# S5 output projection: wide two-bank products for column blocks 2 to 7, with new PSUM bank rotation and a staging buffer

A Trainium2 kernel in raw Bass, reviewed for correctness before it was run.

## The reference

~~~python
import math
import jax, jax.numpy as jnp
from jax import lax
import numpy as np
D_MODEL = 1024
BATCH = 1
SEQ = 256
DEPTH = 2
N_MIXERS = 3
D_FF = 2816
RMS_EPS = 1e-6
S5_WIDTH = D_MODEL
S5_GROUP = 16
S5_GROUPS = S5_WIDTH // S5_GROUP
S5_STATE = 64
S5_CHUNK = 128
S5_DT_MIN = 1e-3
S5_DT_MAX = 1e-1
SB_HEAD_DIM = 64
SB_HEADS = D_MODEL // SB_HEAD_DIM
SB_BLOCK = 128
LRU_WIDTH = D_MODEL
LRU_BLOCK_WIDTH = 256
LRU_BLOCKS = LRU_WIDTH // LRU_BLOCK_WIDTH
LRU_CONV = 4
LRU_C = 8.0
N_S5 = len(range(0, DEPTH, N_MIXERS))
N_SB = len(range(1, DEPTH, N_MIXERS))
N_LRU = len(range(2, DEPTH, N_MIXERS))
kernel_name = "hybrid_s5_stickbreak_rglru_macaron"
def rms_norm(x, g):
    xf = x.astype(jnp.float32)
    y = xf * lax.rsqrt(jnp.mean(xf * xf, axis=-1, keepdims=True) + RMS_EPS)
    return (y * g.astype(jnp.float32)).astype(x.dtype)
def swiglu_ffn(h, w_in, w_out):
    gate, up = jnp.split(h @ w_in, 2, axis=-1)
    return (jax.nn.silu(gate) * up) @ w_out
def _linear_recurrence_op(left, right):
    a_l, b_l = left
    a_r, b_r = right
    return a_r * a_l, a_r * b_l + b_r
def s5_mixer(h, w_in, lam_re, lam_im, log_dt, b_re, b_im, c_re, c_im, d_skip, w_out):
    f32 = jnp.float32
    bsz, seq, _ = h.shape
    u = (h @ w_in).astype(f32)
    lam = lax.complex(lam_re.astype(f32), lam_im.astype(f32))
    lam_dt = lam * jnp.exp(log_dt.astype(f32))[:, None]
    lam_bar = jnp.exp(lam_dt)
    b_bar = ((lam_bar - 1.0) / lam)[:, :, None] * lax.complex(b_re.astype(f32), b_im.astype(f32))
    c = lax.complex(c_re.astype(f32), c_im.astype(f32))
    decay_pow = jnp.exp(lam_dt[None] * jnp.arange(1, S5_CHUNK + 1, dtype=f32)[:, None, None])
    n_chunks = seq // S5_CHUNK
    u_blocks = u.reshape(bsz, n_chunks, S5_CHUNK, S5_GROUPS, S5_GROUP).transpose(1, 0, 2, 3, 4)
    a_elems = jnp.broadcast_to(lam_bar, (bsz, S5_CHUNK, S5_GROUPS, S5_STATE))
    def chunk_step(state, u_blk):
        bu = jnp.einsum('gph,btgh->btgp', b_bar, u_blk.astype(jnp.complex64))
        _, s = lax.associative_scan(_linear_recurrence_op, (a_elems, bu), axis=1)
        s = s + decay_pow[None] * state[:, None]
        y_blk = jnp.einsum('ghp,btgp->btgh', c, s).real
        return s[:, -1], y_blk
    state0 = jnp.zeros((bsz, S5_GROUPS, S5_STATE), jnp.complex64)
    _, y = lax.scan(chunk_step, state0, u_blocks)
    y = y.transpose(1, 0, 2, 3, 4).reshape(bsz, seq, S5_WIDTH) + d_skip.astype(f32) * u
    z = jax.nn.gelu(y).astype(h.dtype)
    val, gate = jnp.split(z @ w_out, 2, axis=-1)
    return val * jax.nn.sigmoid(gate)
def stick_breaking_mixer(h, w_qkv, w_out):
    f32 = jnp.float32
    bsz, seq, _ = h.shape
    qkv = (h @ w_qkv).reshape(bsz, seq, 3, SB_HEADS, SB_HEAD_DIM)
    q = qkv[:, :, 0].astype(f32) * (SB_HEAD_DIM ** -0.5)
    k = qkv[:, :, 1].astype(f32)
    v = qkv[:, :, 2].astype(f32)
    n_blocks = seq // SB_BLOCK
    q_blocks = q.reshape(bsz, n_blocks, SB_BLOCK, SB_HEADS, SB_HEAD_DIM).transpose(1, 0, 2, 3, 4)
    key_pos = jnp.arange(seq)
    def attend(args):
        q_blk, blk = args
        logits = jnp.einsum('bqhd,bkhd->bhqk', q_blk, k)
        query_pos = blk * SB_BLOCK + jnp.arange(SB_BLOCK)
        causal = key_pos[None, :] < query_pos[:, None]
        log_keep = jnp.where(causal, jax.nn.log_sigmoid(-logits), 0.0)
        log_remaining = lax.cumsum(log_keep, axis=3, reverse=True) - log_keep
        weights = jnp.where(causal, jnp.exp(jax.nn.log_sigmoid(logits) + log_remaining), 0.0)
        return jnp.einsum('bhqk,bkhd->bqhd', weights, v)
    o = lax.map(attend, (q_blocks, jnp.arange(n_blocks)))
    o = o.transpose(1, 0, 2, 3, 4).reshape(bsz, seq, D_MODEL).astype(h.dtype)
    return o @ w_out
def rglru_mixer(h, w_in, conv_w, conv_b, w_a, b_a, w_x, b_x, lam, w_out):
    f32 = jnp.float32
    bsz, seq, _ = h.shape
    branch_gelu, branch_rnn = jnp.split(h @ w_in, 2, axis=-1)
    xc = lax.conv_general_dilated(
        branch_rnn, conv_w[:, None, :], window_strides=(1,), padding=[(LRU_CONV - 1, 0)],
        dimension_numbers=('NWC', 'WIO', 'NWC'), feature_group_count=LRU_WIDTH) + conv_b
    xb = xc.reshape(bsz, seq, LRU_BLOCKS, LRU_BLOCK_WIDTH)
    r = jax.nn.sigmoid(jnp.einsum('blnc,ncd->blnd', xb, w_a) + b_a).reshape(bsz, seq, LRU_WIDTH)
    i = jax.nn.sigmoid(jnp.einsum('blnc,ncd->blnd', xb, w_x) + b_x).reshape(bsz, seq, LRU_WIDTH)
    log_a = (-LRU_C * r.astype(f32)) * jax.nn.softplus(-lam.astype(f32))
    a = jnp.exp(log_a)
    gated_x = (i * xc).astype(f32) * jnp.sqrt(-jnp.expm1(2.0 * log_a))
    _, hseq = lax.associative_scan(_linear_recurrence_op, (a, gated_x), axis=1)
    y = (jax.nn.gelu(branch_gelu.astype(f32)) * hseq).astype(h.dtype)
    return y @ w_out
def setup_inputs(seed: int = 0) -> dict:
    key = jax.random.key(seed)
    ks = iter(jax.random.split(key, 40))
    def dense(shape, fan_in):
        return jax.random.normal(next(ks), shape, jnp.float32) * (fan_in ** -0.5)
    def gain(shape):
        return 1.0 + 0.02 * jax.random.normal(next(ks), shape, jnp.float32)
    def small(shape):
        return 0.01 * jax.random.normal(next(ks), shape, jnp.float32)
    x = jax.random.normal(next(ks), (BATCH, SEQ, D_MODEL), jnp.float32)
    inp = {"x": x}
    inp["ffn1_norm"] = gain((DEPTH, D_MODEL))
    inp["ffn1_w_in"] = dense((DEPTH, D_MODEL, 2 * D_FF), D_MODEL)
    inp["ffn1_w_out"] = dense((DEPTH, D_FF, D_MODEL), D_FF)
    inp["mix_norm"] = gain((DEPTH, D_MODEL))
    inp["ffn2_norm"] = gain((DEPTH, D_MODEL))
    inp["ffn2_w_in"] = dense((DEPTH, D_MODEL, 2 * D_FF), D_MODEL)
    inp["ffn2_w_out"] = dense((DEPTH, D_FF, D_MODEL), D_FF)
    inp["final_norm"] = gain((D_MODEL,))
    inp["s5_w_in"] = dense((N_S5, D_MODEL, S5_WIDTH), D_MODEL)
    inp["s5_lam_re"] = -0.5 + small((N_S5, S5_GROUPS, S5_STATE))
    inp["s5_lam_im"] = (math.pi * jnp.arange(S5_STATE, dtype=jnp.float32))[None, None, :] + small((N_S5, S5_GROUPS, S5_STATE))
    inp["s5_log_dt"] = jax.random.uniform(next(ks), (N_S5, S5_GROUPS), jnp.float32,
                                          math.log(S5_DT_MIN), math.log(S5_DT_MAX))
    inp["s5_b_re"] = dense((N_S5, S5_GROUPS, S5_STATE, S5_GROUP), 2 * S5_GROUP)
    inp["s5_b_im"] = dense((N_S5, S5_GROUPS, S5_STATE, S5_GROUP), 2 * S5_GROUP)
    inp["s5_c_re"] = dense((N_S5, S5_GROUPS, S5_GROUP, S5_STATE), S5_STATE)
    inp["s5_c_im"] = dense((N_S5, S5_GROUPS, S5_GROUP, S5_STATE), S5_STATE)
    inp["s5_d"] = jax.random.normal(next(ks), (N_S5, S5_WIDTH), jnp.float32)
    inp["s5_w_out"] = dense((N_S5, S5_WIDTH, 2 * D_MODEL), S5_WIDTH)
    inp["sb_w_qkv"] = dense((N_SB, D_MODEL, 3 * D_MODEL), D_MODEL)
    inp["sb_w_out"] = dense((N_SB, D_MODEL, D_MODEL), D_MODEL)
    inp["lru_w_in"] = dense((N_LRU, D_MODEL, 2 * LRU_WIDTH), D_MODEL)
    inp["lru_conv_w"] = dense((N_LRU, LRU_CONV, LRU_WIDTH), LRU_CONV)
    inp["lru_conv_b"] = small((N_LRU, LRU_WIDTH))
    inp["lru_w_a"] = dense((N_LRU, LRU_BLOCKS, LRU_BLOCK_WIDTH, LRU_BLOCK_WIDTH), LRU_BLOCK_WIDTH)
    inp["lru_b_a"] = small((N_LRU, LRU_BLOCKS, LRU_BLOCK_WIDTH))
    inp["lru_w_x"] = dense((N_LRU, LRU_BLOCKS, LRU_BLOCK_WIDTH, LRU_BLOCK_WIDTH), LRU_BLOCK_WIDTH)
    inp["lru_b_x"] = small((N_LRU, LRU_BLOCKS, LRU_BLOCK_WIDTH))
    a0 = jax.random.uniform(next(ks), (N_LRU, LRU_WIDTH), jnp.float32, 0.9, 0.999)
    p = jnp.exp(jnp.log(a0) / LRU_C)
    inp["lru_lambda"] = jnp.log(p) - jnp.log1p(-p)
    inp["lru_w_out"] = dense((N_LRU, LRU_WIDTH, D_MODEL), LRU_WIDTH)
    return inp
def reference(x, ffn1_norm, ffn1_w_in, ffn1_w_out, mix_norm, ffn2_norm, ffn2_w_in, ffn2_w_out, final_norm,
              s5_w_in, s5_lam_re, s5_lam_im, s5_log_dt, s5_b_re, s5_b_im, s5_c_re, s5_c_im, s5_d, s5_w_out,
              sb_w_qkv, sb_w_out,
              lru_w_in, lru_conv_w, lru_conv_b, lru_w_a, lru_b_a, lru_w_x, lru_b_x, lru_lambda, lru_w_out):
    h = x
    for layer in range(DEPTH):
        h = h + 0.5 * swiglu_ffn(rms_norm(h, ffn1_norm[layer]), ffn1_w_in[layer], ffn1_w_out[layer])
        hn = rms_norm(h, mix_norm[layer])
        kind = layer % N_MIXERS
        j = layer // N_MIXERS
        if kind == 0:
            mixed = s5_mixer(hn, s5_w_in[j], s5_lam_re[j], s5_lam_im[j], s5_log_dt[j], s5_b_re[j], s5_b_im[j],
                             s5_c_re[j], s5_c_im[j], s5_d[j], s5_w_out[j])
        elif kind == 1:
            mixed = stick_breaking_mixer(hn, sb_w_qkv[j], sb_w_out[j])
        else:
            mixed = rglru_mixer(hn, lru_w_in[j], lru_conv_w[j], lru_conv_b[j], lru_w_a[j], lru_b_a[j],
                                lru_w_x[j], lru_b_x[j], lru_lambda[j], lru_w_out[j])
        h = h + mixed
        h = h + 0.5 * swiglu_ffn(rms_norm(h, ffn2_norm[layer]), ffn2_w_in[layer], ffn2_w_out[layer])
    return rms_norm(h, final_norm)
_drawn_inputs = setup_inputs
def setup_inputs(seed=0):
    import zlib
    import numpy as np
    out = dict(_drawn_inputs(seed))
    spreads = {}
    factors = {'ffn1_norm': 4.456,
     'mix_norm': 4.109,
     'ffn2_norm': 5.24,
     'final_norm': 2.991,
     's5_lam_re': 8.0,
     's5_b_re': 2.69,
     's5_b_im': 2.746,
     's5_c_re': 2.687,
     's5_c_im': 2.71}
    for name, (base, spread) in spreads.items():
        noise = np.random.default_rng([zlib.crc32(name.encode()), seed]).standard_normal(out[name].shape)
        drawn = base * np.exp(spread * noise) if base else spread * noise
        out[name] = __import__('jax').numpy.asarray(drawn.astype(out[name].dtype))
    for name, factor in factors.items():
        out[name] = (out[name] * factor).astype(out[name].dtype)
    return out
~~~

## The kernel before

This version passed the check below.

Parts that the change does not touch are left out, as marked.

~~~python
import math
from contextlib import ExitStack
import concourse.bass as bass
from concourse import mybir
F32, F32R, BF16, I32 = mybir.dt.float32, mybir.dt.float32r, mybir.dt.bfloat16, mybir.dt.int32
ALU = mybir.AluOpType
ACT = mybir.ActivationFunctionType
P = 128
SEQ = 256
D = 1024
DF = 2816
KB = D // P
NF = DF // P
EPS = 1e-6
RAW = 3
RING = 4
FFN_UNITS = 3 * NF
S5_IN, S5_OUT = KB, 2 * KB
FFN_BASE = [0, FFN_UNITS + S5_IN + S5_OUT]
S5_BASE = FFN_UNITS
FFN_BASE += [FFN_BASE[1] + FFN_UNITS]
ATT_BASE = FFN_BASE[2] + FFN_UNITS
FFN_BASE += [ATT_BASE + 4 * KB]
UNITS = FFN_BASE[3] + FFN_UNITS
BODY = 4
PREP_TURNS = range(2, NF)
AHEAD = (ATT_BASE + 3 * KB + 4, ATT_BASE + 3 * KB + 5)
TURNS = (NF - 2) // BODY
WIDE_TURNS = BODY * TURNS
assert (NF - 2) % BODY == 0 and (3 * BODY) % RAW == 0 and (3 * BODY) % RING == 0
STEP_ARRAYS, S5_ARRAYS = 4, 5
GROUP, STATE = 16, 64
PAIRS = 32
CH = 2 * GROUP
STEPS = 4
CHUNKS = SEQ // STEPS
QUARTERS = 4
QP = PAIRS // QUARTERS
PAIR_ORDER = (0, 4, 1, 5, 2, 6, 3, 7)
BLOCKS = PAIRS // 4
FIRST_PRODUCT, FIRST_TURNED, KERNEL_TURN, LATE_TURNED, FIRST_ROTATED = 3, 7, 15, 18, 17
SMALL_ROTATIONS = 4
WARM_UP = 12
ROTATIONS = [(0, 1), (2, 3), (4, 5), (6, 7), (8, 9), (10, 11)]
assert 2 ** len(ROTATIONS) == CHUNKS
HEAD = 64
NEG = -1e30
TWO_PI = 2 * math.pi
# ... lines 49 to 55 left out
KEPT = (1, 2)
KEPT_PAIRS = NF // 2
EARLY_HALF = [5 * p + 6 for p in range(KEPT_PAIRS - 2)] + [FFN_UNITS - KEPT_PAIRS - 2, FFN_UNITS - KEPT_PAIRS]
LATE_HALF = [FFN_UNITS - KEPT_PAIRS - 1] + list(range(FFN_UNITS - KEPT_PAIRS + 1, FFN_UNITS))
def trunk(nc, x_in, gains, last_gain, wstream, lam_re, lam_im, log_dt, b_re, b_im, c_re, c_im, skip, out):
    with ExitStack() as ctx:
        def sb(name, shape, dt=F32):
            return ctx.enter_context(nc.sbuf_tensor(name, shape, dt))
        def sem(name):
            return ctx.enter_context(nc.semaphore(name))
# ... lines 66 to 75 left out
        rstd_step = sb("rstd_step", [P, CHUNKS])
        ssq = sb("ssq", [P, 2 * SEQ])
        gain = sb("gain", [P, 6, KB])
        ones = sb("ones", [P, P])
        eps = sb("eps", [P, 1])
        ident = sb("ident", [P, P])
        neg_ident = sb("neg_ident", [P, P], F32R)
        par = sb("par", [P, 20, PAIRS])
        par_i = sb("par_i", [P, PAIRS], I32)
        skip_col = sb("skip_col", [P, BLOCKS])
        with nc.sbuf_tensor("low_part", [P, 4096], F32) as low:
            pass
        m_hi = sb("m_hi", [P, KB, SEQ], F32R)
        m_lo = sb("m_lo", [P, KB, SEQ], F32R)
        with nc.sbuf_tensor("s5_memory", [P, 26 * 1024], F32) as arena:
            pass
        state_in = [low[:, :].rearrange("p (a s) -> p a s", a=PAIRS),
                    arena[:, 0:4096].rearrange("p (a s) -> p a s", a=PAIRS)]
        toep = arena[:, 4096:8192].rearrange("p (a s) -> p a s", a=PAIRS)
        state_out = arena[:, 8192:16384].rearrange("p (r a s) -> p r a s", r=2, a=PAIRS)
        b_pow = arena[:, 16384:24576].rearrange("p (r a s) -> p r a s", r=2, a=PAIRS)
        c_zero = arena[:, 24576:26624].rearrange("p (r a s) -> p r a s", r=2, a=PAIRS)
        b_raw = arena[:, 0:1024].rearrange("p (r a h) -> p r a h", r=2, a=PAIRS)
        c_raw = arena[:, 1024:2048].rearrange("p (r a h) -> p r a h", r=2, a=PAIRS)
        dense = [arena[:, 4096 + 2048 * k:6144 + 2048 * k].rearrange("p (a j h) -> p a j h", a=PAIRS, j=STEPS)
                 for k in range(2)]
        powers = arena[:, 2048:2560].rearrange("p (w j r a) -> p w j r a", w=2, j=STEPS, r=2)
        pool_par = arena[:, 2560:2816].rearrange("p (k w r a) -> p k w r a", k=2, w=2, r=2)
        skip_diag = ssq[:, 0:BLOCKS * CH].rearrange("p (k c) -> p k c", k=BLOCKS)
        rot = arena[:, 16384:20480].rearrange("p (r a c) -> p r a c", r=2, a=PAIRS)
        rho = arena[:, 20480:22528].rearrange("p (a c) -> p a c", a=PAIRS)
        u = arena[:, 22528:24576].rearrange("p (a c) -> p a c", a=PAIRS)
        rot_tmp = arena[:, 24576:26624].rearrange("p (r a c) -> p r a c", r=2, a=PAIRS)
        state_im = arena[:, 24576:25600].rearrange("p (k a c) -> p k a c", k=2, a=QP)
        own_u = arena[:, 25600:26624].rearrange("p (k t n) -> p k t n", k=2, t=2)
        mod = tmp[:, :, :, :].rearrange("p a b t -> p (a b t)").rearrange("p (k n) -> p k n", k=4)
        with nc.sbuf_tensor("h_kept", [P, NF, 2, SEQ], F32R) as h_kept:
            pass
        v = sb("v", [P, 2, D])
        qk = sb("qk", [P, 2, 2, SEQ])
        az = sb("az", [P, 2, 2, 384])
        ez = sb("ez", [P, 2, 384])
        sp_ = sb("softplus", [P, 2, 384])
        x_tok = sb("x_tok", [P, 4, 512])
        y_tok = sb("y_tok", [P, 4, 512])
        above_kept = sb("above_kept", [P, NF * 2 * SEQ - 10240])
        sp_hi = sb("sp_hi", [P, 2, 384], F32R)
        sp_lo = sb("sp_lo", [P, 2, 384], F32R)
# ... lines 124 to 138 left out
        acc = ctx.enter_context(nc.psum_tensor("acc", [P, 4, 512], F32))
        gu = ctx.enter_context(nc.psum_tensor("gu", [P, 2, 512], F32))
        mx = ctx.enter_context(nc.psum_tensor("mx", [P, 2, 512], F32))
# ... lines 142 to 158 left out
        turned, turned_read, kernels_done = sem("turned"), sem("turned_read"), sem("kernels_done")
        toep_act, toep_dve = sem("toep_act"), sem("toep_dve")
        rot_started, rot_ready, decay_ready = sem("rot_started"), sem("rot_ready"), sem("decay_ready")
        u_copied, u_moved, turned_back = sem("u_copied"), sem("u_moved"), sem("turned_back")
        rotated, unrotated, state_cleared = sem("rotated"), sem("unrotated"), sem("state_cleared")
        zeroed, skip_ready, own_done = sem("zeroed"), sem("skip_ready"), sem("own_done")
        u_ready, inflow_done, inflow_read = sem("u_ready"), sem("inflow_done"), sem("inflow_read")
        v_scanned, state_ready = sem("v_scanned"), sem("state_ready")
        y_done, z_ready, z_turned = sem("y_done"), sem("z_ready"), sem("z_turned")
        m_hi_ready, m_ready = sem("m_hi_ready"), sem("m_ready")
        z_reduced, neg_ready = sem("z_reduced"), sem("neg_ready")
        sg_ready, mix_read = sem("sg_ready"), sem("mix_read")
        rcol_done, rcol_ready, v_ready = sem("rcol_done"), sem("rcol_ready"), sem("v_ready")
        att_const, qk_ready, logits_done = sem("att_const"), sem("qk_ready"), sem("logits_done")
        az_ready, ez_ready, ln_ready = sem("az_ready"), sem("ez_ready"), sem("ln_ready")
        sp_ready, arg_done = sem("sp_ready"), sem("arg_done")
        wts_ready, o_done = sem("wts_ready"), sem("o_done")
        dve_step, pool_step = sem("dve_step"), sem("pool_step")
        x_turned, x_copied, row_loaded = sem("x_turned"), sem("x_copied"), sem("row_loaded")
        x_copied_dve = sem("x_copied_dve")
        tok_cleared, tok_ready, tok_squared = sem("tok_cleared"), sem("tok_ready"), sem("tok_squared")
        bias_ready, tok_root, tok_rstd = sem("bias_ready"), sem("tok_root"), sem("tok_rstd")
        gained, even_ready, odd_ready, stored = sem("gained"), sem("even_ready"), sem("odd_ready"), sem("stored")
        def z_of(q):
            return u[:, QP * q:QP * (q + 1), :].rearrange("p a c -> p (a c)").rearrange(
                "p (j i h) -> p j i h", j=STEPS, i=4)
        def turned_z(q):
            return acc[:, q, :].rearrange("p (j t c) -> p t c j", j=STEPS, t=2)
        def kept_bank(d):
            return acc[:, d, :] if d < 4 else (mx, gu)[(d - 4) // 2][:, d % 2, :]
        def first_bank(n, f):
            return (acc if n == 2 else gu)[:, f, :]
        def two_squares(p):
            return tmp[:, p % 2, 0:2, :].rearrange("p k t -> p (k t)")
        def toep_block(half, a, j):
            src = mx[CH * a:CH * (a + 1), half, :].rearrange("p (k s) -> p k s", k=4)[:, :, 0:P - CH * j]
            dst = toep.rearrange("p (k a) s -> p k a s", a=4)[CH * j:CH * (j + 1), 4 * half:4 * half + 4, a, CH * j:P]
            return dst, src
        def turned_state(k):
            return (state_in[k // 8][:, 4 * (k % 8):4 * (k % 8) + 4, :],
                    mx[:, k % 2, :].rearrange("p (a s) -> p a s", a=4))
# ... lines 200 to 259 left out
        def _(act):
            def split_hi(unit, s_raw, s_ring, known=None):
# ... lines 262 to 264 left out
                elif unit >= RING and unit not in AHEAD:
                    act.wait_ge(unit_done, unit - RING + 1)
                act.activation(weights(unit)[0], raw[:, s_raw, :], ACT.Copy).then_inc(hi_ready, 1)
            def split_after(done):
                if done + RING < UNITS:
                    n = done + RING
                    split_hi(n, n % RAW, n % RING)
            def silu(n, f):
                act.wait_ge(gu_scaled, NF * n + f + 1)
                act.activation(tmp[:, f % 2, 2, :], tmp[:, f % 2, 0, :], ACT.Silu).then_inc(silu_ready, 1)
            def round_h(n, f):
                act.wait_ge(h_ready, NF * n + f + 1)
                act.activation(h_tile(n, f)[0], tmp[:, f % 2, 3, :],
                               ACT.Copy).then_inc(hhi_ready, 1)
            def root(n):
                act.wait_ge(sum_ready, n + 1)
                if n == 0:
                    act.wait_ge(eps_ready, 1)
                else:
                    act.wait_ge(rstd_ready, n)
                act.activation(rstd[:, :], mx[:, 1, 0:SEQ], ACT.Sqrt, scale=1.0 / D,
                               bias=eps[:, :]).then_inc(root_ready, 1)
            def root_by_steps(n):
                act.wait_ge(sum_ready, n + 1)
                for j in range(STEPS):
                    rows = slice(CH * j, CH * (j + 1))
                    last = act.activation(rstd_step[rows, :],
                                          mx[rows, 1, 0:SEQ].rearrange("p (c j) -> p c j", j=STEPS)[:, :, j],
                                          ACT.Sqrt, scale=1.0 / D, bias=eps[rows, :])
                last.then_inc(root_ready, 1)
            def ffn_first(n, norm_index):
                root(norm_index)
                split_after(FFN_BASE[n])
                if n == 3:
                    for bank in range(2):
                        act.wait_ge(x_turned, bank + 1)
                        act.activation(x_tok[:, bank, :], acc[:, bank, :], ACT.Copy).then_inc(x_copied, 1)
                silu(n, 0)
                round_h(n, 0)
# ... lines 304 to 312 left out
            def kept_turn(n, f):
# ... lines 314 to 317 left out
                act.activation(tmp[:, f % 2, 2:4, :], (mx, gu)[f % 2][:, :, SEQ:2 * SEQ],
                               ACT.Copy).then_inc(low_copied, 1)
                split_after(g0 + 1)
                silu(n, f)
# ... lines 322 to 337 left out
            def silu_and_round(m, n_f, slot):
                act.wait_ge(gu_scaled, n_f)
                act.activation(tmp[:, m, 2, :], tmp[:, m, 0, :], ACT.Silu).then_inc(silu_ready, 1)
                act.wait_ge(h_ready, n_f)
                act.activation(h_slot(slot)[0], tmp[:, m, 3, :], ACT.Copy).then_inc(hhi_ready, 1)
            def ffn_turn(n, i):
                base = FFN_BASE[n]
                for m in range(BODY):
# ... lines 346 to 352 left out
                    for k in range(3):
                        if k == 1:
                            act.wait_ge(unit_done, 3 * BODY * i + (g0 + 2))
                            act.wait_ge(hlo_ready, BODY * i + (f0 - 1))
                            act.activation(tmp[:, m % 2, 2:4, :], (mx, gu)[m % 2][:, :, SEQ:2 * SEQ],
                                           ACT.Copy).then_inc(low_copied, 1)
                        n0 = g0 + k + RING
                        if not isinstance(i, int) or n0 + 3 * BODY * i < UNITS:
                            act.wait_ge(raw_in[n0 % RAW], (16 * 3 * BODY // RAW) * i + 16 * (n0 // RAW + 1))
                            act.wait_ge(unit_done, 3 * BODY * i + (g0 + k + 1))
                            act.activation(w_hi[:, n0 % RING, :], raw[:, n0 % RAW, :],
                                           ACT.Copy).then_inc(hi_ready, 1)
                        if k == 1:
                            silu_and_round(m % 2, BODY * i + (f0 + 1), m % 2)
            def ffn_loop(n, first, last):
                with act.Fori(first, last) as i:
                    ffn_turn(n, i)
# ... lines 370 to 378 left out
            def squared_pair(n, p):
                two = x[:, 2 * p:2 * p + 2, :].rearrange("p k t -> p (k t)")
                if p == 0:
                    if n:
                        act.wait_ge(sum_ready, n)
                    dst = ssq[:, :]
                else:
# ... lines 386 to 416 left out
            def read_turned(k):
                act.wait_ge(turned, k + 1)
                act.activation(*turned_state(k), ACT.Copy).then_inc(turned_read, 1)
            def read_kernels(half, rows):
                act.wait_ge(zeroed, 1)
                act.wait_ge(kernels_done, half + 1)
                for a in rows:
                    for j in range(STEPS):
                        last = act.activation(*toep_block(half, a, j), ACT.Copy)
                last.then_inc(toep_act, 1)
            def prep_turn(f):
                g0 = gate_unit(FFN_BASE[0], f)
# ... lines 429 to 442 left out
                if late == 12:
                    act.wait_ge(rot_started, 1)
                    act.activation(rho[:, :, 1:CHUNKS], par[:, 19, :].unsqueeze(2).broadcast_to(
                        [P, PAIRS, CHUNKS - 1]), ACT.Copy).then_inc(decay_ready, 1)
                if KERNEL_TURN < f <= KERNEL_TURN + 2:
                    read_kernels(f - KERNEL_TURN - 1, range(0, 2))
# ... lines 449 to 458 left out
            def s5_mixer():
                b = S5_BASE
                def inputs(q):
# ... lines 462 to 466 left out
                    act.activation(own_u[:, q % 2].rearrange("p t (j c) -> p t c j", j=STEPS),
                                   acc[:, q, :].rearrange("p (t c j) -> p t c j", t=2, j=STEPS),
                                   ACT.Copy).then_inc(u_copied, 1)
                inputs(0)
                root_by_steps(1)
# ... lines 472 to 486 left out
                def round_z(q):
                    act.wait_ge(z_turned, q + 1)
                    act.activation(m_hi[:, 2 * q:2 * q + 2, :].rearrange("p t (c j) -> p t c j", j=STEPS),
                                   turned_z(q), ACT.Copy).then_inc(m_hi_ready, 2)
                def low_z(q):
                    act.wait_ge(z_reduced, q + 1)
                    act.activation(m_lo[:, 2 * q:2 * q + 2, :].rearrange("p t (c j) -> p t c j", j=STEPS),
                                   turned_z(q), ACT.Copy).then_inc(m_ready, 2)
                gelu(0)
                gelu(1)
                round_z(0)
                round_z(1)
                gelu(2)
                low_z(0)
                low_z(1)
                round_z(2)
                gelu(3)
                round_z(3)
                act.preload_act_table(ACT.Sigmoid)
                for cb in range(KB):
                    if cb:
                        norm_block(2, cb - 1)
                    split_after(b + KB + 2 * cb)
                    act.wait_ge(unit_done, b + KB + 2 * cb + 2)
                    act.activation(tmp[:, cb % 2, 2, :], gu[:, cb % 2, SEQ:2 * SEQ],
                                   ACT.Sigmoid).then_inc(sg_ready, 1)
                    split_after(b + KB + 2 * cb + 1)
                norm_block(2, KB - 1)
            def attention():
                b = ATT_BASE
                for k in range(3):
                    split_after(b + k)
                root(4)
                for k in range(3, KB):
                    split_after(b + k)
                q_ = b + KB
                def values(t, half):
                    act.activation(v[:, t, 512 * half:512 * half + 512], acc[:, 2 * t + half, :], ACT.Copy,
                                   scale=r_col[:, t:t + 1]).then_inc(v_ready, 1)
# ... lines 526 to 552 left out
                for cb in range(KB):
# ... lines 554 to 564 left out
                    act.wait_ge(o_done, cb + 1)
                    act.activation(m_hi[:, cb, :], acc[:, cb % 2, 0:SEQ], ACT.Copy).then_inc(m_hi_ready, 1)
                for cb in range(KB):
                    if cb:
# ... lines 569 to 599 left out
            for h in range(2):
                half = slice(D // 2 * h, D // 2 * (h + 1))
                for unit in range(2):
                    act.wait_ge(raw_in[unit] if h else first_half[unit], 16)
                    act.activation(w_hi[:, unit, half], raw[:, unit, half],
                                   ACT.Copy).then_inc(hi_ready if h else half_hi, 1)
                    pair = 2 * h + unit
                    scaled_block(0, 2 * pair)
# ... lines 608 to 639 left out
        def _(dve):
# ... lines 641 to 658 left out
            def hidden_high(m, n_f):
                dve.wait_ge(gu_scaled, n_f)
                dve.wait_ge(silu_ready, n_f)
                dve.tensor_tensor(tmp[:, m, 3, :], tmp[:, m, 2, :], tmp[:, m, 1, :], ALU.mult).then_inc(h_ready, 1)
            def hidden_low(m, n_f, slot):
                hi, lo = slot if isinstance(slot, tuple) else h_slot(slot)
                dve.wait_ge(h_ready, n_f)
                dve.wait_ge(hhi_ready, n_f)
                dve.tensor_tensor(lo, tmp[:, m, 3, :], hi.bitcast(F32), ALU.subtract).then_inc(hlo_ready, 1)
            def hidden(m, n_f, slot=None):
                hidden_high(m, n_f)
                hidden_low(m, n_f, m if slot is None else slot)
            def ffn_first(n, norm_index):
# ... lines 672 to 674 left out
                if n == 3:
                    for bank in range(2, 4):
                        dve.wait_ge(x_turned, bank + 1)
                        dve.tensor_copy(x_tok[:, bank, :], acc[:, bank, :]).then_inc(x_copied_dve, 1)
                hidden(0, NF * n + 1, h_tile(n, 0))
                split_after(FFN_BASE[n] + 1)
# ... lines 681 to 756 left out
            def root(n):
                dve.wait_ge(root_ready, n + 1)
                dve.reciprocal(rstd[:, :], rstd[:, :]).then_inc(rstd_ready, 1)
                dve.wait_ge(rstd_ready, n + 1)
# ... lines 761 to 764 left out
            def ffn_update(n, bank):
# ... lines 766 to 769 left out
                two = x[:, 2 * bank:2 * bank + 2, :].rearrange("p k t -> p (k t)")
                dve.scalar_tensor_tensor(two, acc[:, bank, :], 0.5, two, ALU.mult, ALU.add).then_inc(x_ready, 2)
            def norm(n, layer):
                for bank in range(5):
# ... lines 774 to 781 left out
            def s5_product(k):
# ... lines 783 to 797 left out
                else:
                    dve.tensor_tensor(mine, mine, other, (ALU.subtract, ALU.add)[(r + w) % 2]).then_inc(dense_ready, 1)
            def s5_rotation(k, r):
                n = 2 ** k
# ... lines 802 to 811 left out
            def read_kernels(half):
                dve.wait_ge(zeroed, 1)
                dve.wait_ge(kernels_done, half + 1)
                for j in range(STEPS):
                    last = dve.tensor_copy(*toep_block(half, 3, j))
                last.then_inc(toep_dve, 1)
            def prep_turn(f):
                g0 = gate_unit(FFN_BASE[0], f)
# ... lines 820 to 842 left out
            def add_squares(n):
                for p in range(1, KB // 2):
                    dve.wait_ge(sq_ready, 4 * n + p + 1)
                    if p > 1:
                        dve.wait_ge(sq_added, 3 * n + p - 1)
                    dve.tensor_tensor(ssq[:, :], ssq[:, :], two_squares(p), ALU.add).then_inc(sq_added, 1)
            def root_by_steps(n):
                dve.wait_ge(root_ready, n + 1)
                dve.reciprocal(rstd_step[:, :], rstd_step[:, :]).then_inc(rstd_ready, 1)
                dve.wait_ge(rstd_ready, n + 1)
# ... lines 853 to 860 left out
            def s5_scan(q):
# ... lines 862 to 870 left out
                decay = rho[:, QP * q:QP * (q + 1), :].rearrange("p a c -> p (a c)")
                dve.tensor_tensor(mod[:, 0:2, :], flow[:, :, :], both, ALU.mult).then_inc(rotated, 1)
                dve.tensor_tensor(mod[:, 2, :], flow[:, 0, :], sin, ALU.mult)
                dve.tensor_tensor(mod[:, 3, :], flow[:, 1, :], cos, ALU.mult).then_inc(inflow_read, 1)
                dve.wait_ge(rotated, q + 1)
                dve.tensor_tensor(mod[:, 0, :], mod[:, 0, :], mod[:, 1, :], ALU.add).then_inc(turned_back, 1)
                dve.wait_ge(inflow_read, q + 1)
                dve.tensor_tensor(mod[:, 3, :], mod[:, 3, :], mod[:, 2, :], ALU.subtract).then_inc(turned_back, 1)
                for r in range(2):
                    dve.wait_ge(turned_back, 2 * q + r + 1)
                    dve.tensor_tensor_scan(mod[:, 1 + r, :], decay, mod[:, 3 * r, :], 0.0, ALU.mult,
                                           ALU.add).then_inc(v_scanned, 1)
            def s5_state(q):
                both, cos, sin = tables(q)
                real = u[:, QP * q:QP * (q + 1), :]
                each = lambda k: mod[:, k, :].rearrange("p (a c) -> p a c", a=QP)[:, :, 0:CHUNKS - 1]
                dve.wait_ge(v_scanned, 2 * q + 2)
                dve.tensor_tensor(mod[:, 0:4:3, :], mod[:, 1:3, :], both, ALU.mult).then_inc(unrotated, 1)
                dve.wait_ge(own_done, q + 1)
                dve.memset(real[:, :, 0:1], 0.0)
# ... lines 891 to 895 left out
                if q >= 2:
                    dve.wait_ge(y_done, q - 1)
                dve.tensor_tensor(state_im[:, q % 2, :, 1:CHUNKS], each(1), each(2), ALU.add).then_inc(state_ready, 1)
            def s5_low(q):
                dve.wait_ge(m_hi_ready, 2 * q + 2)
                m = (t[:, 2 * q:2 * q + 2, :].rearrange("p t (c j) -> p t c j", j=STEPS) for t in (m_lo, m_hi))
                lo, hi = m
                for t in range(2):
                    last = dve.tensor_tensor(lo[:, t], turned_z(q)[:, t], hi[:, t].bitcast(F32), ALU.subtract)
                last.then_inc(m_ready, 2)
            def s5_mixer():
                b = S5_BASE
# ... lines 908 to 920 left out
                s5_scan(2)
                s5_scale_u(3)
                s5_state(2)
                s5_scan(3)
                s5_state(3)
                split_after(b + 5)
                s5_low(2)
                split_after(b + 6)
                split_after(b + 7)
                s5_low(3)
                for cb in range(KB):
                    split_after(b + KB + 2 * cb)
                    dve.wait_ge(sg_ready, cb + 1)
                    if cb >= 2:
                        dve.wait_ge(x_ready, KB + cb - 1)
                    dve.tensor_tensor(tmp[:, cb % 2, 3, :], gu[:, cb % 2, 0:SEQ], tmp[:, cb % 2, 2, :],
                                      ALU.mult).then_inc(mix_read, 1)
                    dve.wait_ge(mix_read, cb + 1)
                    dve.tensor_tensor(x[:, cb, :], x[:, cb, :], tmp[:, cb % 2, 3, :], ALU.add).then_inc(x_ready, 1)
                    split_after(b + KB + 2 * cb + 1)
                    if cb:
                        low_part(2, cb - 1)
                low_part(2, KB - 1)
            def attention():
                b = ATT_BASE
                for k in range(3):
                    split_after(b + k)
                root(4)
                for k in range(3, KB):
                    split_after(b + k)
                dve.wait_ge(rcol_done, 1)
                dve.tensor_copy(r_col[:, :], mx[:, 0, 0:2]).then_inc(rcol_ready, 1)
                def scale_qk(cb):
                    dve.wait_ge(unit_done, b + KB + 2 * cb + 2)
# ... lines 955 to 990 left out
                for cb in range(KB):
                    dve.wait_ge(unit_done, b + 3 * KB + cb + 1)
                    dve.tensor_tensor(x[:, cb, :], x[:, cb, :], out_bank(cb), ALU.add).then_inc(x_ready, 1)
                    if cb:
                        low_part(5, cb - 1)
# ... lines 996 to 1034 left out
            def updated(bank):
# ... lines 1036 to 1039 left out
                dve.scalar_tensor_tensor(y_tok[:, bank, :], acc[:, bank, :], 0.5, x_tok[:, bank, :], ALU.mult,
                                         ALU.add).then_inc(tok_ready, 1)
            def times_gain(bank):
                dve.wait_ge(tok_ready, bank + 1)
                dve.tensor_tensor(x_tok[:, bank, :], y_tok[:, bank, :], gain_row[:, bank % 2, :],
                                  ALU.mult).then_inc(gained, 1)
            def first_sum(t):
                dve.wait_ge(tok_squared, 2 * t + 1)
                dve.tensor_scalar(bias_tok[:, t:t + 1], sum_tok[:, 2 * t:2 * t + 1], 1.0 / D, EPS, ALU.mult,
                                  ALU.add).then_inc(bias_ready, 1)
            def token_rstd(t):
                dve.wait_ge(tok_root, t + 1)
# ... lines 1052 to 1073 left out
        def _(pe):
            def three(dst, unit_slot, cols, hi, lo, start, stop, check=False):
                if isinstance(unit_slot, int):
                    unit_slot = w_hi[:, unit_slot, :], w_lo[:, unit_slot, :]
                a, b_ = unit_slot[0][:, cols], unit_slot[1][:, cols]
                pe.matmul(dst, a, hi, start=start, stop=False, skip_group_check=check)
                pe.matmul(dst, a, lo, start=False, stop=False, skip_group_check=check)
                return pe.matmul(dst, b_, hi, start=False, stop=stop, skip_group_check=check)
            def column_unit(dst, s, kbs=range(KB)):
                for kb in kbs:
                    last = three(dst, s, slice(P * kb, P * kb + P), g_hi[:, kb, :], g_lo[:, kb, :],
                                 kb == 0, kb == KB - 1)
                if kbs[-1] == KB - 1:
                    last.then_inc(unit_done, 1)
            def wide_unit(bank, s):
                for kb in range(KB):
                    pe.matmul(bank.rearrange("p (r t) -> p r t", r=2), w_hi[:, s, P * kb:P * kb + P],
                              g_both[:, :, kb, :], start=kb == 0, stop=False, skip_group_check=True)
                for kb in range(KB):
                    last = pe.matmul(bank[:, 0:SEQ], w_lo[:, s, P * kb:P * kb + P], g_hi[:, kb, :], start=False,
                                     stop=kb == KB - 1, skip_group_check=True)
                last.then_inc(unit_done, 1)
            def two_units(bank, n, ready, first, hi, lo, kbs=range(KB)):
                for kb in kbs:
                    if kb == 0:
                        pe.wait_ge(lo_ready, n + 2)
                    pe.wait_ge(ready, first + kb + 1)
                    for r in range(2):
                        mm = three(bank[:, SEQ * r:SEQ * (r + 1)], (n + r) % RING, slice(P * kb, P * kb + P),
                                   hi[:, kb, :], lo[:, kb, :], kb == 0 and r == 0, kb == KB - 1, check=True)
                        if kb == KB - 1:
                            mm.then_inc(unit_done, 1)
# ... lines 1106 to 1169 left out
            def squares(n):
                pe.wait_ge(sq_added, 3 * (n + 1))
                pe.matmul(mx[:, 1, 0:SEQ], ones[:, :], ssq[:, 0:SEQ], start=True, stop=False)
                mm = pe.matmul(mx[:, 1, 0:SEQ], ones[:, :], ssq[:, SEQ:2 * SEQ], start=False, stop=True)
                mm.then_inc(sum_ready, 1)
            def first_squares(p):
                pe.wait_ge(sq_ready, p + 1)
# ... lines 1177 to 1179 left out
                if p:
                    mm.then_inc(sq_added if p < KB // 2 - 1 else sum_ready, 1)
                if p == KB // 2 - 1:
                    pe.sem_inc(sq_added, 1)
            def tokens_first():
                pe.wait_ge(x_ready, 5 * KB)
                for bank in range(4):
                    t, half = bank // 2, bank % 2
                    for k in range(4):
                        mm = pe.transpose(acc[:, bank, P * k:P * (k + 1)], x[:, 4 * half + k, P * t:P * (t + 1)],
                                          ident[:, :])
                    mm.then_inc(x_turned, 1)
            def ffn_first(n, norm_index):
                if n:
                    pe.wait_ge(gu_scaled, NF * n)
                if n == 1:
                    pe.wait_ge(mix_read, KB - 1)
                if n == 3:
                    pe.wait_ge(x_ready, 5 * KB - 1)
                if n:
                    two_units(first_bank(n, 0), FFN_BASE[n], g_ready, KB * norm_index, g_hi, g_lo)
                    squares(norm_index)
                    if n == 3:
                        tokens_first()
                else:
                    for pair in range(KB // 2):
                        for r in range(2):
                            pe.wait_ge(lo_ready if pair >= 2 else half_lo, r + 1)
                            for kb in (2 * pair, 2 * pair + 1):
                                pe.wait_ge(g_ready, kb + 1)
                                mm = three(gu[:, 0, SEQ * r:SEQ * (r + 1)], r, slice(P * kb, P * kb + P),
                                           g_hi[:, kb, :], g_lo[:, kb, :], kb == 0 and r == 0, kb == KB - 1,
                                           check=True)
                            if pair == KB // 2 - 1:
                                mm.then_inc(unit_done, 1)
                        if pair:
                            first_squares(pair - 1)
                    first_squares(KB // 2 - 1)
            def ffn_second(n):
                g = gate_unit(FFN_BASE[n], 1)
                if n:
                    pe.wait_ge(gu_scaled, NF * n)
                if n == 1:
                    pe.wait_ge(mix_read, KB)
                if n == 3:
                    pe.wait_ge(x_ready, 5 * KB)
                pe.wait_ge(lo_ready, g + 1)
                column_unit(first_bank(n, 1)[:, 0:SEQ], g % RING)
                pe.wait_ge(lo_ready, g + 2)
                column_unit(first_bank(n, 1)[:, SEQ:2 * SEQ], (g + 1) % RING)
                if n in KEPT:
                    return
                pe.wait_ge(lo_ready, g + 3)
                pe.wait_ge(hlo_ready, NF * n + 1)
                if n == 3:
                    pe.wait_ge(x_copied, 2)
                    pe.wait_ge(x_copied_dve, 2)
                down_unit(n, (g + 2) % RING, 0, first=True)
            def ffn_turn(n, i):
                base = FFN_BASE[n]
                for m in range(BODY):
# ... lines 1241 to 1253 left out
                    elif not last_turn(m + 1, i):
                        pe.wait_ge(lo_ready, 3 * BODY * i + (g0 + 3))
                        pe.wait_ge(hlo_ready, BODY * i + f0)
                        down_unit(n, (g0 + 2) % RING, (m + 1) % 2)
            def ffn_loop(n, first, last):
                with pe.Fori(first, last) as i:
                    ffn_turn(n, i)
# ... lines 1261 to 1355 left out
            def s5_inflow(q):
                pe.wait_ge(u_ready, q + 1)
                if q >= 2:
                    pe.wait_ge(inflow_read, q - 1)
                bank = (gu, mx)[q % 2]
                for a in range(QP):
# ... lines 1362 to 1403 left out
            PASSES = ("hi*hi", "hi*lo", "lo*hi")
            def value_gate(cb, kbs, passes, first=False, last=False, rs=range(2)):
                n = S5_BASE + KB + 2 * cb
                for kb in kbs:
# ... lines 1408 to 1421 left out
            def s5_mixer():
# ... lines 1423 to 1453 left out
                s5_reduce(1)
                pe.wait_ge(inflow_read, 3)
                early, third, late = range(4), range(4, 6), range(6, KB)
                value_gate(0, early, ("hi*hi",), first=True)
# ... lines 1458 to 1463 left out
                value_gate(1, third, ("hi*hi",))
                value_gate(0, third, ("lo*hi",), rs=(0,))
                s5_outflow(3)
                value_gate(0, range(6), ("lo*hi",), rs=(1,))
                s5_turn(3)
                value_gate(0, third, ("hi*lo",))
                value_gate(1, third, ("hi*lo",))
                value_gate(0, late, PASSES, last=True)
                value_gate(1, range(6), ("lo*hi",))
                value_gate(1, late, PASSES, last=True)
                for cb in range(2, KB):
                    n = b + KB + 2 * cb
                    pe.wait_ge(mix_read, cb - 1)
                    for r in range(2):
                        pe.wait_ge(lo_ready, n + r + 1)
                        output_unit(gu[:, cb % 2, SEQ * r:SEQ * (r + 1)], (n + r) % RING)
            def output_unit(dst, s):
                for kb in range(KB):
                    mm = three(dst, s, slice(P * kb, P * kb + P), m_hi[:, kb, :], m_lo[:, kb, :],
                               kb == 0, kb == KB - 1)
                mm.then_inc(unit_done, 1)
            def attention():
                b = ATT_BASE
                for kb in range(KB):
                    pe.wait_ge(lo_ready, b + kb + 1)
                    pe.wait_ge(g_ready, 4 * KB + kb + 1)
                    s = (b + kb) % RING
                    for t in range(2):
# ... lines 1492 to 1626 left out
        def _(pool):
# ... lines 1628 to 1632 left out
            def norm(n):
                for p in range(1, KB // 2):
                    pool.wait_ge(sq_ready, 4 * n + p + 1)
                    if p > 1:
                        pool.wait_ge(sq_added, 3 * n + p - 1)
                    pool.tensor_tensor(ssq[:, :], ssq[:, :], two_squares(p), ALU.add).then_inc(sq_added, 1)
            def halves(fn):
                for g2 in range(2):
                    fn(slice(STATE * g2, STATE * (g2 + 1)), slice(GROUP * g2, GROUP * (g2 + 1)))
            def s5_rates():
# ... lines 1643 to 1646 left out
                step(tt(par[:, 18:20, :], par[:, 0:2, :], par[:, 0:2, :], ALU.mult))
                tt(par[:, 18, :], par[:, 18, :], par[:, 19, :], ALU.add).then_inc(par_ready, 1)
            def s5_half_angles():
                pr = lambda k: par[:, k, :]
# ... lines 1651 to 1847 left out
def kernel(**inputs):
# ... lines 1849 to 1853 left out
    for name, a in lay_out({k: np.asarray(v) for k, v in inputs.items()}).items():
        a = np.ascontiguousarray(a)
        arrays[f"{name}_dram"] = a
        args.append(nc.dram_tensor(f"{name}_dram", a.shape, mybir.dt.from_np(a.dtype), kind="ExternalInput").ap())
    out = nc.dram_tensor("out_dram", (SEQ, D), F32, kind="ExternalOutput").ap()
# ... lines 1859 to 1862 left out
~~~

## The change

The value and gate products of the S5 output projection for blocks 2 to 7 move from three half-bank matmuls per weight block to `wide_unit`. There the high weights multiply the high and low parts of z in one 512-column pass, so `m_hi` and `m_lo` become two views of one tensor `m_both`. Each unit fills a whole bank. The scalar engine copies the low halves into `mixed`, the vector engine adds the high halves, and the sigmoid and product then read from SBUF. The blocks rotate over `mx`, `acc` and `gu`, so the tensor engine no longer waits at every block for the product of the block two before it.

~~~diff
--- before.py
+++ after.py
@@ -84,10 +84,10 @@
         par_i = sb("par_i", [P, PAIRS], I32)
         skip_col = sb("skip_col", [P, BLOCKS])
         with nc.sbuf_tensor("low_part", [P, 4096], F32) as low:
             pass
-        m_hi = sb("m_hi", [P, KB, SEQ], F32R)
-        m_lo = sb("m_lo", [P, KB, SEQ], F32R)
+        m_both = sb("m", [P, 2, KB, SEQ], F32R)
+        m_hi, m_lo = m_both[:, 0], m_both[:, 1]
         with nc.sbuf_tensor("s5_memory", [P, 26 * 1024], F32) as arena:
             pass
         state_in = [low[:, :].rearrange("p (a s) -> p a s", a=PAIRS),
                     arena[:, 0:4096].rearrange("p (a s) -> p a s", a=PAIRS)]
@@ -107,8 +107,9 @@
         u = arena[:, 22528:24576].rearrange("p (a c) -> p a c", a=PAIRS)
         rot_tmp = arena[:, 24576:26624].rearrange("p (r a c) -> p r a c", r=2, a=PAIRS)
         state_im = arena[:, 24576:25600].rearrange("p (k a c) -> p k a c", k=2, a=QP)
         own_u = arena[:, 25600:26624].rearrange("p (k t n) -> p k t n", k=2, t=2)
+        mixed = arena[:, 25600:26624].rearrange("p (k r t) -> p k r t", k=2, r=2)
         mod = tmp[:, :, :, :].rearrange("p a b t -> p (a b t)").rearrange("p (k n) -> p k n", k=4)
         with nc.sbuf_tensor("h_kept", [P, NF, 2, SEQ], F32R) as h_kept:
             pass
         v = sb("v", [P, 2, D])
@@ -167,8 +168,9 @@
         y_done, z_ready, z_turned = sem("y_done"), sem("z_ready"), sem("z_turned")
         m_hi_ready, m_ready = sem("m_hi_ready"), sem("m_ready")
         z_reduced, neg_ready = sem("z_reduced"), sem("neg_ready")
         sg_ready, mix_read = sem("sg_ready"), sem("mix_read")
+        mix_copied, mix_summed = sem("mix_copied"), sem("mix_summed")
         rcol_done, rcol_ready, v_ready = sem("rcol_done"), sem("rcol_ready"), sem("v_ready")
         att_const, qk_ready, logits_done = sem("att_const"), sem("qk_ready"), sem("logits_done")
         az_ready, ez_ready, ln_ready = sem("az_ready"), sem("ez_ready"), sem("ln_ready")
         sp_ready, arg_done = sem("sp_ready"), sem("arg_done")
@@ -183,8 +185,10 @@
             return u[:, QP * q:QP * (q + 1), :].rearrange("p a c -> p (a c)").rearrange(
                 "p (j i h) -> p j i h", j=STEPS, i=4)
         def turned_z(q):
             return acc[:, q, :].rearrange("p (j t c) -> p t c j", j=STEPS, t=2)
+        def mix_banks(cb):
+            return mx if cb in (2, 6) else gu if cb == 5 else acc[:, 2:4, :] if cb == 4 else acc[:, 0:2, :]
         def kept_bank(d):
             return acc[:, d, :] if d < 4 else (mx, gu)[(d - 4) // 2][:, d % 2, :]
         def first_bank(n, f):
             return (acc if n == 2 else gu)[:, f, :]
@@ -507,11 +511,21 @@
                     if cb:
                         norm_block(2, cb - 1)
                     split_after(b + KB + 2 * cb)
                     act.wait_ge(unit_done, b + KB + 2 * cb + 2)
-                    act.activation(tmp[:, cb % 2, 2, :], gu[:, cb % 2, SEQ:2 * SEQ],
-                                   ACT.Sigmoid).then_inc(sg_ready, 1)
-                    split_after(b + KB + 2 * cb + 1)
+                    if cb >= 2:
+                        if cb >= 4:
+                            act.wait_ge(mix_read, cb - 1)
+                        act.activation(mixed[:, cb % 2], mix_banks(cb)[:, :, SEQ:2 * SEQ],
+                                       ACT.Copy).then_inc(mix_copied, 1)
+                        split_after(b + KB + 2 * cb + 1)
+                        act.wait_ge(mix_summed, cb - 1)
+                        gate = mixed[:, cb % 2, 1, :]
+                    else:
+                        gate = gu[:, cb, SEQ:2 * SEQ]
+                    act.activation(tmp[:, cb % 2, 2, :], gate, ACT.Sigmoid).then_inc(sg_ready, 1)
+                    if cb < 2:
+                        split_after(b + KB + 2 * cb + 1)
                 norm_block(2, KB - 1)
             def attention():
                 b = ATT_BASE
                 for k in range(3):
@@ -929,16 +943,25 @@
                 split_after(b + 7)
                 s5_low(3)
                 for cb in range(KB):
                     split_after(b + KB + 2 * cb)
+                    value = gu[:, cb % 2, 0:SEQ]
+                    if cb >= 2:
+                        dve.wait_ge(mix_copied, cb - 1)
+                        dve.tensor_tensor(mixed[:, cb % 2], mix_banks(cb)[:, :, 0:SEQ], mixed[:, cb % 2],
+                                          ALU.add).then_inc(mix_summed, 1)
+                        value = mixed[:, cb % 2, 0, :]
+                        split_after(b + KB + 2 * cb + 1)
+                        dve.wait_ge(mix_summed, cb - 1)
                     dve.wait_ge(sg_ready, cb + 1)
                     if cb >= 2:
                         dve.wait_ge(x_ready, KB + cb - 1)
-                    dve.tensor_tensor(tmp[:, cb % 2, 3, :], gu[:, cb % 2, 0:SEQ], tmp[:, cb % 2, 2, :],
+                    dve.tensor_tensor(tmp[:, cb % 2, 3, :], value, tmp[:, cb % 2, 2, :],
                                       ALU.mult).then_inc(mix_read, 1)
                     dve.wait_ge(mix_read, cb + 1)
                     dve.tensor_tensor(x[:, cb, :], x[:, cb, :], tmp[:, cb % 2, 3, :], ALU.add).then_inc(x_ready, 1)
-                    split_after(b + KB + 2 * cb + 1)
+                    if cb < 2:
+                        split_after(b + KB + 2 * cb + 1)
                     if cb:
                         low_part(2, cb - 1)
                 low_part(2, KB - 1)
             def attention():
@@ -1084,14 +1107,14 @@
                     last = three(dst, s, slice(P * kb, P * kb + P), g_hi[:, kb, :], g_lo[:, kb, :],
                                  kb == 0, kb == KB - 1)
                 if kbs[-1] == KB - 1:
                     last.then_inc(unit_done, 1)
-            def wide_unit(bank, s):
+            def wide_unit(bank, s, both=g_both):
                 for kb in range(KB):
                     pe.matmul(bank.rearrange("p (r t) -> p r t", r=2), w_hi[:, s, P * kb:P * kb + P],
-                              g_both[:, :, kb, :], start=kb == 0, stop=False, skip_group_check=True)
+                              both[:, :, kb, :], start=kb == 0, stop=False, skip_group_check=True)
                 for kb in range(KB):
-                    last = pe.matmul(bank[:, 0:SEQ], w_lo[:, s, P * kb:P * kb + P], g_hi[:, kb, :], start=False,
+                    last = pe.matmul(bank[:, 0:SEQ], w_lo[:, s, P * kb:P * kb + P], both[:, 0, kb, :], start=False,
                                      stop=kb == KB - 1, skip_group_check=True)
                 last.then_inc(unit_done, 1)
             def two_units(bank, n, ready, first, hi, lo, kbs=range(KB)):
                 for kb in kbs:
@@ -1192,9 +1215,9 @@
             def ffn_first(n, norm_index):
                 if n:
                     pe.wait_ge(gu_scaled, NF * n)
                 if n == 1:
-                    pe.wait_ge(mix_read, KB - 1)
+                    pe.wait_ge(mix_summed, KB - 3)
                 if n == 3:
                     pe.wait_ge(x_ready, 5 * KB - 1)
                 if n:
                     two_units(first_bank(n, 0), FFN_BASE[n], g_ready, KB * norm_index, g_hi, g_lo)
@@ -1218,10 +1241,8 @@
             def ffn_second(n):
                 g = gate_unit(FFN_BASE[n], 1)
                 if n:
                     pe.wait_ge(gu_scaled, NF * n)
-                if n == 1:
-                    pe.wait_ge(mix_read, KB)
                 if n == 3:
                     pe.wait_ge(x_ready, 5 * KB)
                 pe.wait_ge(lo_ready, g + 1)
                 column_unit(first_bank(n, 1)[:, 0:SEQ], g % RING)
@@ -1472,12 +1493,19 @@
                 value_gate(1, range(6), ("lo*hi",))
                 value_gate(1, late, PASSES, last=True)
                 for cb in range(2, KB):
                     n = b + KB + 2 * cb
-                    pe.wait_ge(mix_read, cb - 1)
+                    if cb == 2:
+                        pe.wait_ge(inflow_read, 4)
+                        pe.wait_ge(sum_ready, 2)
+                        pe.wait_ge(root_ready, 2)
+                    elif cb == 5:
+                        pe.wait_ge(mix_read, 2)
+                    elif cb >= 6:
+                        pe.wait_ge(mix_summed, cb - 5 if cb == 6 else 2)
                     for r in range(2):
                         pe.wait_ge(lo_ready, n + r + 1)
-                        output_unit(gu[:, cb % 2, SEQ * r:SEQ * (r + 1)], (n + r) % RING)
+                        wide_unit(mix_banks(cb)[:, r, :], (n + r) % RING, m_both)
             def output_unit(dst, s):
                 for kb in range(KB):
                     mm = three(dst, s, slice(P * kb, P * kb + P), m_hi[:, kb, :], m_lo[:, kb, :],
                                kb == 0, kb == KB - 1)
~~~

## The check

The check is the build for the chip, then a run in the instruction-level simulator with its race detector on. The run must end, and the outputs must be finite and agree with the reference within bounds. The ways it can end:

A. it passes
B. a data race: two accesses to the same memory (SBUF, PSUM or DRAM) that nothing orders, a PSUM bank conflict among them
C. a semaphore race: a wait that different increments can meet, or an increment or clear that is not ordered with a wait and can change what the wait sees
D. deadlock or hang: instructions wait on each other for ever, whether the build finds the cycle, the simulator stops, or the run times out
E. NaN or inf turns up in an output or on the way
F. wrong values: finite, but they differ from the reference by more than the check allows
G. a read of memory that was never written or still holds another tile's data, or an access out of bounds
H. the build refuses the kernel: no space, an operand or instruction that the hardware rules do not allow, or a check of the builder such as low-precision accumulation
I. the chip stops the program with an error

## The review, before the run

**PSUM banks (highest risk).** `mix_banks` gives cb 2 `mx`, 3 `acc[0:2]`, 4 `acc[2:4]`, 5 `gu`, 6 `mx`, 7 `acc[0:2]`.
- cb 2: `mx` last held inflow 3, and earlier the norm-1 sum. `inflow_read` 4 is the count after `s5_scan(3)`. `root_ready` 2 follows the four reads of `root_by_steps(1)`.
- cb 3 and 4 have no wait of their own. The last readers of `acc` are `low_z(0)`, `low_z(1)`, `s5_low(2)` and `s5_low(3)`, which produce `m_lo`. The last `value_gate(…, late, PASSES, last=True)` calls need `m_lo` blocks 6 and 7. The old cb 2 unit already read all of `m_lo` on that ordering. `s5_low(2)` waits `m_hi_ready` 6, which ACT reaches after both `low_z` calls.
- cb 5: `mix_read` 2 covers both gu banks, used by cb 0 and 1.
- cb 6: `mix_summed` 1 is the sum of cb 2. cb 7: `mix_summed` 2 is the sum of cb 3. Each sum follows `mix_copied`, so ACT's read is covered too.
- FFN 1: `mix_summed` KB-3 = 5 is cb 6. That covers gu (cb 5 is 4) and `mx`, which `squares(2)` writes next. `acc` from cb 7 is covered because `two_units` needs `g_ready` for block 7, which follows that block's x update. The wait dropped from `ffn_second` is implied by the same chain.

**`mixed` buffer.** It is 2·2·256 = 1024 floats at arena 25600, exactly over `own_u`.
- First writes (cb 2, 3) come after `unit_done` of those units, so they follow every PE read of `own_u`. Any move of u out of it precedes inflow, so it is ordered as well.
- Reuse: ACT at cb ≥ 4 waits `mix_read` cb-1, which is the product of cb-2.
- RAW: DVE waits `mix_copied` cb-1. ACT and DVE both wait `mix_summed` cb-1 before reading the sum. The in-place add is element for element, with one PSUM input.

**`tmp[:, cb % 2, 2, :]`.** The PE wait on `mix_read` used to protect it. Now ACT's sigmoid follows `mix_summed` cb-1, which DVE issues after the product of cb-2 and after its own `wait_ge(mix_read, …)`. Safe at cb 2 and 3 also. `tmp[..., 3, :]` keeps its `x_ready` wait.

**Deadlock.** ACT runs the second `split_after` between its copy and its wait on `mix_summed`. DVE runs the matching low split after its sum and before `sg_ready`. Hence DVE's need for that high part never waits on the sigmoid. Weights for cb 4 are split during cb 2 and need only cb 2's units done. The raw slot for unit b+KB+9 needs the low part of b+KB+6, made at cb 1. No cycle.

**Counts.** `mix_copied` and `mix_summed` reach 6, each from one engine. `mix_read`, `sg_ready`, `x_ready`, `hi_ready` and `unit_done` totals are unchanged.

**Arithmetic.** Columns 0:256 of a bank get w_hi·m_hi + w_lo·m_hi, and columns 256:512 get w_hi·m_lo. Their sum is the old three-pass result. `start` at kb 0 covers the whole bank, so the PSUM page's bank-wide clear harms nothing. r = 0 stays value and r = 1 stays gate.

**Layout.** `m_both` is 4096 floats, the size of `low` and of the old pair, so addresses do not move. Each wide output is 512 fp32, one bank. Slices of the `m_hi` and `m_lo` views keep their old shapes.

**Least trusted place.** `mixed` lengthens the life of arena floats 25600 to 26624. Tensors allocated after `h_kept` share the arena, and some of their declarations are not shown. A constant written there early by Pool or DMA would race. The visible ones end near 12800, so an overlap is unlikely.

Chances: A 0.86, B 0.06, C 0.01, D 0.02, E 0.01, F 0.02, G 0.01, H 0.01, I 0.00.

Forecast: A

## The result

The version passed the check. It also gave the right result on a Trainium2 chip.

## Which parts matter

Each of these was run through the same check:

- the change without its part at lines 1222 to 1479 (from `if n == 1:`) of the kernel before: failed with a data race ("PsumBankConflict: PSUM bank conflict (core 0): Activation READ(gu) and the earlier PE WRITE(gu) both use PSUM bank 4, partitions 0-31, and nothing orders them: the earlier instruction is PE instruction #2650 and engine Activation is only synchronized with PE instructions through #2630. Two engines may not access one 2048-byte PSUM bank within the same 32-partition quadrant at the same time, reads included and whether or not their bytes overlap (here partitions 0-127 on PE and 0-127 on Activation): the bank is one single-ported RAM per partition and the h")

## Why

The full version passed the check and gave the right result on a chip. The one run with a part left out kept the new reading code and the new wait in `ffn_first`, but restored the old tensor-engine loop and the old wait in `ffn_second`. It ended in a data race on `gu` between an Activation read and a PE write. So the readers and the bank rotation on the tensor engine belong together. That run does not test any single wait.

**Banks.** The new readers take whole banks through `mix_banks(cb)`, and the writer follows with `wide_unit(mix_banks(cb)[:, r, :], …)`. In the run with the part left out, the old loop still wrote `gu[:, cb % 2, …]` for every block from 2 on, while the scalar engine read both banks of `gu` at cb 5. The old loop lets PE start cb 6, which writes `gu` bank 0, at `pe.wait_ge(mix_read, cb - 1)`. That is 5, the product of cb 4, so nothing orders it after the copy of cb 5. The message fits this place, but its instruction numbers are not tied to a trip here.

**Waits on the tensor engine.**
- cb 2 takes `mx` after `inflow_read` 4 and `root_ready` 2, the last reads of inflow and of the norm sum.
- cb 5 takes `gu` after `mix_read` 2, the products of cb 0 and cb 1.
- cb 6 waits for `mix_summed` 1, the sum of cb 2, which used `mx`.
- cb 7 waits for `mix_summed` 2, the sum of cb 3, which used `acc[:, 0:2, :]`.

A wait of 1 at cb 7 would mark only the sum of cb 2, so that line would not cover `acc[:, 0:2, :]`. The `lo_ready` wait may still order it, since the vector engine calls the split for that unit at cb 5, after the sum of cb 3 (not run).

**Into the next FFN.** `pe.wait_ge(mix_summed, KB - 3)` is 5, the sum of cb 6. That lies past the sum of cb 5, the last reader of `gu`. `ffn_second` comes later on the same engine, so its own wait for `mix_read` could go. A wait of 3 would stop at cb 4 and leave `gu` uncovered by this line (not run).

**Two readers of one bank.** The scalar engine copies columns 256 to 511 and the vector engine adds columns 0 to 255 of the same banks. The vector engine first runs `dve.wait_ge(mix_copied, cb - 1)`, so the two never read together. A freeing wait on `mix_summed` therefore also covers the scalar read. Without the `mix_copied` wait the two reads would be unordered, and the sum could also read a stale `mixed` (not run).

**The staging buffer.** `mixed[:, cb % 2]` has two slots. From cb 4 the scalar engine waits `mix_read` cb-1, the product of cb-2, before it overwrites a slot. Both consumers of the sum wait `mix_summed` cb-1. The slots lie over `own_u`, whose uses, partly left out above, come before the copy of cb 2.

**Progress.** The scalar engine issues its second `split_after` before it waits for `mix_summed`. The vector engine sums before its own second split. A vector split moved ahead of the sum, together with a scalar split left behind the wait, would have each wait for the other if the low split needs the high one; that split body is left out above (not run).

**Numbers.** One bank holds w_hi·m_hi plus w_lo·m_hi in its first half and w_hi·m_lo in its second. The add gives the same three products as `three`, in another order of summation. `start=kb == 0` acts on a full-bank output, so its bank-wide clear removes no bits that another open group needs.

**Not settled.** Some of the surrounding code is left out above, such as the waits in `value_gate` that order the old readers of `acc` before cb 3 and cb 4. The pass stands behind them. Whether each new wait is necessary was not run.

## On a chip

This version also gave the right result on a Trainium2 chip, so little is left open for that run. A pass does not fix how engine timings fall on another run. The PSUM page of the Trainium skill says overlapping accesses to one bank and quadrant raise an error and can return wrong data, so the rotation rests on the waits in the code, not on timing.

## The review in hindsight

The forecast was right. The deciding step was numbering the waits against the bank map: `mix_summed` 1 is the sum of cb 2 and frees `mx`, 2 is the sum of cb 3 and frees `acc`, and 5 is the sum of cb 6 and frees `gu` and `mx`. Adding that "Each sum follows `mix_copied`" closed the scalar engine's read with the same semaphore.

The review also saw that the dropped PE wait on `mix_read` had been one protection of `tmp[:, cb % 2, 2, :]`, and found another chain through `mix_summed`.

The claim for cb 3 and cb 4 rests partly on code left out above, and it was argued soundly from the old cb 2 unit having read all of `m_lo` on the same ordering. The place named as least trusted, the tail of the arena, was a fair one, since the declarations after `sp_lo` are not all visible. The pass showed no conflict there. No real flaw was found.

## What to carry to other kernels

When a change moves results to other PSUM banks, list for each trip which bank is written and which semaphore value marks its last read, and change writer and readers together. The run with the tensor-engine part left out shows that readers on the new map beside a writer on the old one conflict on a bank. Where two engines read different columns of one bank within the same 32-partition quadrant, order those reads too, because the PSUM page of the Trainium skill counts reads against reads there as collisions.
